# Rescheduling the norm-row matmuls in the memory-value phase and the rotary table computation on VectorE

A Trainium2 kernel in raw Bass, reviewed for correctness before it was run.

## The reference

~~~python
import math
import jax, jax.numpy as jnp
from jax import lax
import numpy as np
D_MODEL = 2048
BATCH = 1
SEQ = 256
DEPTH = 1
N_MEM = 256
D_MIX = D_MODEL
RET_WIDTH = D_MIX // 2
LRU_WIDTH = D_MIX - RET_WIDTH
RET_HEADS = 4
RET_HEAD_DIM = RET_WIDTH // RET_HEADS
RET_CHUNK = 128
ROPE_BASE = 10000.0
LRU_BLOCKS = 8
LRU_BLOCK_DIM = LRU_WIDTH // LRU_BLOCKS
LRU_CONV = 4
LRU_C = 8.0
XA_HEADS = 4
XA_HEAD_DIM = D_MODEL // XA_HEADS
D_FF = 5632
FFN_CONV = 3
EPS = 1e-6
IN_COLS = 4 * RET_WIDTH + 2 * LRU_WIDTH
kernel_name = 'hymba_retention_rglru_block'
def rms_norm(x, g):
    xf = x.astype(jnp.float32)
    y = xf * lax.rsqrt(jnp.mean(xf * xf, axis=-1, keepdims=True) + EPS)
    return (y * g.astype(jnp.float32)).astype(x.dtype)
def causal_dwconv(x, w, b):
    K, C = w.shape
    y = lax.conv_general_dilated(x, w[:, None, :].astype(x.dtype), window_strides=(1,),
                                 padding=((K - 1, 0),), dimension_numbers=('NWC', 'WIO', 'NWC'),
                                 feature_group_count=C)
    return y + b.astype(x.dtype)
def rotary(t, pos):
    half = t.shape[-1] // 2
    inv = ROPE_BASE ** (-jnp.arange(half, dtype=jnp.float32) / half)
    ang = pos.astype(jnp.float32)[..., None] * inv
    cos = jnp.cos(ang)[:, :, None, :]
    sin = jnp.sin(ang)[:, :, None, :]
    t1, t2 = t[..., :half], t[..., half:]
    return jnp.concatenate([t1 * cos - t2 * sin, t1 * sin + t2 * cos], axis=-1)
def retention(q, k, v):
    B, S, H, Dk = q.shape
    Dv = v.shape[-1]
    C = RET_CHUNK
    N = S // C
    log_g = jnp.log(1.0 - 2.0 ** (-5.0 - jnp.arange(H, dtype=jnp.float32)))
    idx = jnp.arange(C, dtype=jnp.float32)
    diff = idx[:, None] - idx[None, :]
    intra = jnp.where(diff >= 0, jnp.exp(log_g[:, None, None] * jnp.maximum(diff, 0.0)), 0.0)
    q_dec = jnp.exp(log_g[:, None] * (idx + 1.0))[None, :, :, None]
    k_dec = jnp.exp(log_g[:, None] * (C - 1.0 - idx))[None, :, :, None]
    chunk_dec = jnp.exp(log_g * C)[None, :, None, None]
    def to_chunks(t):
        return t.reshape(B, N, C, H, t.shape[-1]).transpose(1, 0, 3, 2, 4)
    def step(state, qkv):
        qc, kc, vc = qkv
        s = jnp.einsum('bhid,bhjd->bhij', qc, kc) * intra
        inner = jnp.einsum('bhij,bhje->bhie', s, vc)
        cross = jnp.einsum('bhid,bhde->bhie', qc * q_dec, state)
        state = state * chunk_dec + jnp.einsum('bhjd,bhje->bhde', kc * k_dec, vc)
        return state, inner + cross
    state0 = jnp.zeros((B, H, Dk, Dv), jnp.float32)
    _, out = lax.scan(step, state0, (to_chunks(q), to_chunks(k), to_chunks(v)))
    return out.transpose(1, 0, 3, 2, 4).reshape(B, S, H, Dv)
def rg_lru(u, w_a, b_a, w_x, b_x, lam):
    B, S, W = u.shape
    uf = u.astype(jnp.float32)
    ub = uf.reshape(B, S, LRU_BLOCKS, LRU_BLOCK_DIM)
    r = jax.nn.sigmoid(jnp.einsum('bsnc,ncd->bsnd', ub, w_a.astype(jnp.float32)) + b_a.astype(jnp.float32)).reshape(B, S, W)
    i = jax.nn.sigmoid(jnp.einsum('bsnc,ncd->bsnd', ub, w_x.astype(jnp.float32)) + b_x.astype(jnp.float32)).reshape(B, S, W)
    log_a = LRU_C * r * jax.nn.log_sigmoid(lam.astype(jnp.float32))
    a = jnp.exp(log_a)
    b = jnp.sqrt(-jnp.expm1(2.0 * log_a)) * (i * uf)
    def combine(lhs, rhs):
        a1, b1 = lhs
        a2, b2 = rhs
        return a1 * a2, a2 * b1 + b2
    _, h = lax.associative_scan(combine, (a, b), axis=1)
    return h.astype(u.dtype)
def hybrid_mixer(xn, pos, w_in, ret_g, conv_w, conv_b, w_a, b_a, w_x, b_x, lam, w_out):
    B, S, _ = xn.shape
    h = xn @ w_in
    R, L = RET_WIDTH, LRU_WIDTH
    q, k, v, g, u, y = jnp.split(h, [R, 2 * R, 3 * R, 4 * R, 4 * R + L], axis=-1)
    shp = (B, S, RET_HEADS, RET_HEAD_DIM)
    rq = rotary(q.reshape(shp).astype(jnp.float32), pos)
    rk = rotary(k.reshape(shp).astype(jnp.float32), pos) * (RET_HEAD_DIM ** -0.5)
    rv = v.reshape(shp).astype(jnp.float32)
    ret = retention(rq, rk, rv)
    ret = ret * lax.rsqrt(jnp.mean(ret * ret, axis=-1, keepdims=True) + EPS)
    ret = (ret.reshape(B, S, R) * ret_g.astype(jnp.float32) * jax.nn.silu(g.astype(jnp.float32))).astype(xn.dtype)
    uc = causal_dwconv(u, conv_w, conv_b)
    lru = rg_lru(uc, w_a, b_a, w_x, b_x, lam) * jax.nn.gelu(y)
    return jnp.concatenate([ret, lru], axis=-1) @ w_out
def cross_attend(xn, memn, wq, wk, wv, wo):
    B, S, _ = xn.shape
    M = memn.shape[1]
    q = (xn @ wq).reshape(B, S, XA_HEADS, XA_HEAD_DIM)
    k = (memn @ wk).reshape(B, M, XA_HEADS, XA_HEAD_DIM)
    v = (memn @ wv).reshape(B, M, XA_HEADS, XA_HEAD_DIM)
    scores = jnp.einsum('bshd,bmhd->bhsm', q, k).astype(jnp.float32) * (XA_HEAD_DIM ** -0.5)
    p = jax.nn.softmax(scores, axis=-1).astype(v.dtype)
    o = jnp.einsum('bhsm,bmhd->bshd', p, v).reshape(B, S, XA_HEADS * XA_HEAD_DIM)
    return o @ wo
def conv_ffn(xn, w_up, conv_w, conv_b, w_down):
    h = causal_dwconv(xn @ w_up, conv_w, conv_b)
    a, b = jnp.split(h, 2, axis=-1)
    return (jax.nn.silu(a) * b) @ w_down
def setup_inputs(seed: int = 0) -> dict:
    key = jax.random.key(seed)
    ks = jax.random.split(key, 28)
    f32 = jnp.float32
    def nrm(k, shape, fan_in):
        return jax.random.normal(k, shape, f32) * (fan_in ** -0.5)
    def gain(k, shape):
        return 1.0 + 0.02 * jax.random.normal(k, shape, f32)
    def bias(k, shape):
        return 0.01 * jax.random.normal(k, shape, f32)
    x = jax.random.normal(ks[0], (BATCH, SEQ, D_MODEL), f32)
    mem = jax.random.normal(ks[1], (BATCH, N_MEM, D_MODEL), f32)
    offset = jax.random.randint(ks[2], (BATCH, 1), 0, 4096, dtype=jnp.int32)
    positions = (offset + jnp.arange(SEQ, dtype=jnp.int32)[None, :]).astype(jnp.int32)
    u = jax.random.uniform(ks[12], (DEPTH, LRU_WIDTH), f32, minval=0.9, maxval=0.999)
    a0 = u ** (1.0 / LRU_C)
    rg_lambda = jnp.log(a0) - jnp.log1p(-a0)
    return {
        'x': x,
        'mem': mem,
        'positions': positions,
        'norm1_g': gain(ks[3], (DEPTH, D_MODEL)),
        'w_in': nrm(ks[4], (DEPTH, D_MODEL, IN_COLS), D_MODEL),
        'ret_g': gain(ks[5], (DEPTH, RET_WIDTH)),
        'rg_conv_w': nrm(ks[6], (DEPTH, LRU_CONV, LRU_WIDTH), LRU_CONV),
        'rg_conv_b': bias(ks[7], (DEPTH, LRU_WIDTH)),
        'rg_wa': nrm(ks[8], (DEPTH, LRU_BLOCKS, LRU_BLOCK_DIM, LRU_BLOCK_DIM), LRU_BLOCK_DIM),
        'rg_ba': bias(ks[9], (DEPTH, LRU_BLOCKS, LRU_BLOCK_DIM)),
        'rg_wx': nrm(ks[10], (DEPTH, LRU_BLOCKS, LRU_BLOCK_DIM, LRU_BLOCK_DIM), LRU_BLOCK_DIM),
        'rg_bx': bias(ks[11], (DEPTH, LRU_BLOCKS, LRU_BLOCK_DIM)),
        'rg_lambda': rg_lambda,
        'w_out': nrm(ks[13], (DEPTH, D_MIX, D_MODEL), D_MIX),
        'norm2_g': gain(ks[14], (DEPTH, D_MODEL)),
        'norm_mem_g': gain(ks[15], (DEPTH, D_MODEL)),
        'xa_wq': nrm(ks[16], (DEPTH, D_MODEL, D_MODEL), D_MODEL),
        'xa_wk': nrm(ks[17], (DEPTH, D_MODEL, D_MODEL), D_MODEL),
        'xa_wv': nrm(ks[18], (DEPTH, D_MODEL, D_MODEL), D_MODEL),
        'xa_wo': nrm(ks[19], (DEPTH, D_MODEL, D_MODEL), D_MODEL),
        'norm3_g': gain(ks[20], (DEPTH, D_MODEL)),
        'ffn_w_up': nrm(ks[21], (DEPTH, D_MODEL, 2 * D_FF), D_MODEL),
        'ffn_conv_w': nrm(ks[22], (DEPTH, FFN_CONV, 2 * D_FF), FFN_CONV),
        'ffn_conv_b': bias(ks[23], (DEPTH, 2 * D_FF)),
        'ffn_w_down': nrm(ks[24], (DEPTH, D_FF, D_MODEL), D_FF),
        'final_g': gain(ks[25], (D_MODEL,)),
    }
def reference(x, mem, positions, norm1_g, w_in, ret_g, rg_conv_w, rg_conv_b, rg_wa, rg_ba,
              rg_wx, rg_bx, rg_lambda, w_out, norm2_g, norm_mem_g, xa_wq, xa_wk, xa_wv, xa_wo,
              norm3_g, ffn_w_up, ffn_conv_w, ffn_conv_b, ffn_w_down, final_g):
    for l in range(DEPTH):
        x = x + hybrid_mixer(rms_norm(x, norm1_g[l]), positions, w_in[l], ret_g[l],
                             rg_conv_w[l], rg_conv_b[l], rg_wa[l], rg_ba[l], rg_wx[l], rg_bx[l],
                             rg_lambda[l], w_out[l])
        memn = rms_norm(mem, norm_mem_g[l])
        x = x + cross_attend(rms_norm(x, norm2_g[l]), memn, xa_wq[l], xa_wk[l], xa_wv[l], xa_wo[l])
        x = x + conv_ffn(rms_norm(x, norm3_g[l]), ffn_w_up[l], ffn_conv_w[l], ffn_conv_b[l], ffn_w_down[l])
    return rms_norm(x, final_g)
_drawn_inputs = setup_inputs
def setup_inputs(seed=0):
    import zlib
    import numpy as np
    out = dict(_drawn_inputs(seed))
    spreads = {}
    factors = {'norm1_g': 3.171,
     'ret_g': 6.429,
     'rg_conv_b': 3.195,
     'rg_ba': 8.0,
     'rg_bx': 8.0,
     'norm2_g': 8.0,
     'norm_mem_g': 8.0,
     'norm3_g': 12.353,
     'ffn_conv_b': 24.126,
     'final_g': 7.406}
    for name, (base, spread) in spreads.items():
        noise = np.random.default_rng([zlib.crc32(name.encode()), seed]).standard_normal(out[name].shape)
        drawn = base * np.exp(spread * noise) if base else spread * noise
        out[name] = __import__('jax').numpy.asarray(drawn.astype(out[name].dtype))
    for name, factor in factors.items():
        out[name] = (out[name] * factor).astype(out[name].dtype)
    return out
~~~

## The kernel before

This version deadlocked:

~~~text
DeadlockException: Deadlock detected!
simulate(): machine quiescent with 40 timeline(s) still parked — deadlock:
  core 0 I-114: parked on SemWait { wait: SyncWait { sync_type: semaphore, id: 150, ant_name: Some("lru_lo"), wait_mode: sem_ge_imm, wait_value: Some(8), wait_reg: None }, receive_overhead_ns: 8 }
  core 0 I-214: parked on DeviceAcquire { device: Engine { engine: PE, component: WAIT_STAGE }, role: OTHER, parts: DeviceParts { mask: 65535, mode: 0 } }
  core 0 I-214: parked on SemWait { wait: SyncWait { sync_type: semaphore, id: 129, ant_name: Some("diag_ready"), wait_mode: sem_ge_imm, wait_value: Some(1), wait_reg: None }, receive_overhead_ns: 29 }
  core 0 I-215: parked on DeviceAcquire { device: Engine { engine: PE, component: WAIT_STAGE }, role: OTHER, parts: DeviceParts { mask: 65535, mode: 0 } }
  core 0 I-217: parked on DeviceAcquire { device: Engine { engine: PE, component: WAIT_STAGE }, role: OTHER, parts: DeviceParts { mask: 65535, mode: 0 } }
  core 0 I-218: parked on DeviceAcquire { device: Engine { engine: PE, component: WAIT_STAGE }, role: OTHER, parts: DeviceParts { mask: 65535, mode: 0 } }
  core 0 I-219: parked on DeviceAcquire { device: Engine { engine: PE, component: WAIT_STAGE }, role: OTHER, parts: DeviceParts { mask: 65535, mode: 0 } }
  core 0 I-220: parked on DeviceAcquire { device: Engine { engine: PE, component: WAIT_STAGE }, role: OTHER, parts: DeviceParts { mask: 65535, mode: 0 } }
[cut]
~~~

Parts that the change does not touch are left out, as marked.

~~~python
from contextlib import ExitStack
import numpy as np
import concourse.bass as bass
from concourse import mybir
F32 = mybir.dt.float32
F32R = mybir.dt.float32r
I32 = mybir.dt.int32
ALU = mybir.AluOpType
ACT = mybir.ActivationFunctionType
AX_X = mybir.AxisListType.X
ds = bass.ds
P = 128
D = 2048
T = 256
TT = T // P
KT = D // P
R = 1024
RH = 4
RD = R // RH
LB = 8
XH = 4
XD = D // XH
FF = 5632
EPS = 1e-6
NF = FF // P
GF = 4
NG = NF // GF
CG = 512
NCG = D // CG
C_VM, C_KM = 0, 16
C_YU = C_KM + KT
C_V = C_YU + 16
C_H = C_V + 8
C_OP = C_H + 6 * RH
C_Q = C_OP + 16
C_XO = C_Q + KT
C_F = C_XO + 16
NC = C_F + 2 * NF + NF
W_KM, W_YU, W_H, W_Q, W_F = 0, 16, 32, 56, 72
PAN = 1024
WIDE_ORDER = ((0, 0), (0, 1), (0, 2), (1, 0), (1, 1), (1, 2), (0, 3), (1, 3))
MEM_PIECES = ((0, 2), (2, 4), (4, 8), (8, 12), (12, 16))
O_GM, O_G1, O_G2, O_G3 = 0, KT, 2 * KT, 3 * KT
O_RETG = 4 * KT
O_CW = O_RETG + R // P
O_CB = O_CW + 4 * LB
O_BA, O_BX, O_LAM = O_CB + LB, O_CB + 2 * LB, O_CB + 3 * LB
O_INV = O_LAM + LB
O_FC = O_INV + 1
NCOL = O_FC + 4 * 2 * NF
# ... lines 51 to 71 left out
def build(nc, stream, cols, xin, memin, xt_in, memt_in, pos, gates, decay, ident_in, gfin_in, out):
    with ExitStack() as ctx:
        def sb(name, shape, dt=F32):
            return ctx.enter_context(nc.sbuf_tensor(name, shape, dt))
        def sem(name):
            return ctx.enter_context(nc.semaphore(name))
# ... lines 78 to 109 left out
        xstage = scr[:, 0:2, :]
        row_mem = csr[:, 0, :]
        zout = vm
        ps = ctx.enter_context(nc.psum_tensor("ps", [P, 8, 512], F32))
        bankA, bankB = ps[:, 6, :], ps[:, 7, :]
        raw_landed = [sem(f"raw_landed{i}") for i in range(4)]
        hi_done, lo_done, panels_used = sem("hi_done"), sem("lo_done"), sem("panels_used")
        hl_copied = sem("hl_copied")
        par_in, ident_in_s, pos_in, mask_in, fpar_in = (sem(n) for n in ("par_in", "id_in", "pos_in", "mask_in", "fpar_in"))
# ... lines 119 to 151 left out
        def _(sp):
            for s in range(4):
                sp.dma_start(raw[:, s, :], stream[s]).then_inc(raw_landed[s], 16)
            with sp.Fori(1, NC // 2) as m:
                for s in range(4):
                    sp.wait_ge(lo_done, 4 * m + (s - 3))
                    sp.dma_start(raw[:, s, :], stream[4 * m + s]).then_inc(raw_landed[s], 16)
            for n in range(2):
                for tt in range(TT):
                    sp.wait_ge(out_ready[tt], n + 1)
                    sp.dma_start(out[tt * P:(tt + 1) * P, n * R:(n + 1) * R],
                                 zout[:, tt, n * R:(n + 1) * R]).then_inc(out_sem, 16)
            sp.wait_ge(out_sem, 16 * 2 * TT)
        @block.gpsimd
        def _(pool):
            nc.gpsimd.memset(ones[:], 1.0).then_inc(ones_set, 1)
            pool.wait_ge(lru_lo, LB)
            pool.dma_start(xres[:], xin.rearrange("(t p) d -> p t d", p=P)).then_inc(xres_in, 16)
            pool.dma_start(gfin, gfin_in).then_inc(gfin_sem, 16)
        @block.tensor
        def _(pe):
            def mm(o, l, r, start, stop):
                return nc.tensor.matmul(o, l, r, start=start, stop=stop, skip_group_check=True)
            def narrow(m, pr, lhs, at={}):
                acc = ps[:, 4 + pr, :]
                for s in range(2):
                    pe.wait_ge(lo_done, 4 * m + (2 * pr + s + 1))
                    for k in range(8):
                        kk = 8 * s + k
                        if kk in at:
                            at[kk]()
                        w = slice(k * P, (k + 1) * P)
                        mm(acc, whi[:, 2 * pr + s, w], lhs[:, kk].rearrange("p a b -> p (a b)"), kk == 0, False)
                        last = mm(acc[:, :T], wlo[:, 2 * pr + s, w], lhs[:, kk, 0, :], False, kk == KT - 1)
                    last.then_inc(panels_used, 1)
            def wide(m, pr, lhs, kts, banks, start, stop, mid=None):
                for s in range(2):
                    pe.wait_ge(lo_done, 4 * m + (2 * pr + s + 1))
                    for k in range(2):
                        kt = kts[2 * s + k]
                        w = slice(k * CG, (k + 1) * CG)
                        hi, lo = whi[:, 2 * pr + s, w], wlo[:, 2 * pr + s, w]
                        first, end = start and s + k == 0, stop and s + k == 2
                        for tt in range(TT):
                            x_hi = lhs[:, kt, 0, tt * P:(tt + 1) * P]
                            x_lo = lhs[:, kt, 1, tt * P:(tt + 1) * P]
                            o = ps[:, banks + tt, :]
                            mm(o, x_hi, hi, first, False)
                            mm(o, x_hi, lo, False, False)
                            last = mm(o, x_lo, hi, False, end)
                    last.then_inc(panels_used, 1)
                    if s == 0 and mid:
                        mid()
            def row_of(n):
                pe.wait_ge(diag_ready, n + 1)
                for tt in range(TT):
                    last = mm(bankA[:, tt * P:(tt + 1) * P], ones[:], tmp[:, 6, tt * P:(tt + 1) * P], True, True)
                last.then_inc(row_done, 1)
            def norm_tr(g):
                pe.wait_ge(stage_ready, 2 * g + 2)
                for j in range(4):
                    if j % 2 == 0 and not isinstance(g, int) or g > 0:
                        pe.wait_ge(nt_lo, 4 * g - 2 + j // 2 * 2)
                    bank = bankA if j < 2 else bankB
                    for tt in range(TT):
                        last = nc.tensor.transpose(bank[:, (j % 2) * T + tt * P:(j % 2) * T + (tt + 1) * P],
                                                   stage[:, g % 2, tt, j * P:(j + 1) * P], ident[:])
                    if j % 2:
                        last.then_inc(nt_tr, 1)
            def vm_at(n):
                if n == 3:
                    pe.wait_ge(ones_set, 1)
                    row_of(0)
                elif n == 9:
                    row_of(1)
            for n in range(16):
                g, kp = WIDE_ORDER[n % 8]
                if n in (0, 1, 2, 6):
                    pe.wait_ge(mt_lo, 4 * kp + 4)
                wide(n // 2, n % 2, mixT, range(4 * kp, 4 * kp + 4), 2 * g, kp == 0, kp == 3,
                     (lambda n=n: vm_at(n)) if n in (3, 9) else None)
            with pe.Fori(0, KT // 2) as i:
                for pr in range(2):
                    narrow(C_KM // 2 + i, pr, mixT)
            pe.wait_ge(xt_lo, KT)
            with pe.Fori(0, LB) as n:
                narrow(C_YU // 2 + n, 0, xT)
                narrow(C_YU // 2 + n, 1, xT)
                pe.wait_ge(uc_ready, n + 1)
                pe.wait_ge(gw_in, 16 * n + 16)
                mm(bankA[:, :T], gw[:, :P], scr[:, 3, :], True, True)
                mm(bankA[:, T:], gw[:, P:], scr[:, 3, :], True, True).then_inc(gates_done, 1)
            for n, (g, kp) in enumerate(WIDE_ORDER):
                wide(C_V // 2 + n // 2, n % 2, xT, range(4 * kp, 4 * kp + 4), 2 * g, kp == 0, kp == 3)
            def ret_scores(h):
                pe.wait_ge(qk_ready, 4 * h + 4)
                for e in range(2):
                    mm(bankA[:, :T], scr[:, 2 + e, :P], scr[:, e, :], e == 0, e == 1)
                for e in range(2):
                    last = mm(bankA[:, T:T + P], scr[:, 2 + e, P:], scr[:, e, P:], e == 0, e == 1)
                last.then_inc(s_done, 1)
            def ret_out(h):
                pe.wait_ge(sm_ready, 2 * h + 2)
                v0, v1 = (vbuf[:, jt, ds(h * RD, RD)] for jt in range(2))
                s0 = scr[:, 4:6, :].rearrange("p a b -> p (a b)")
                mm(bankB[:, :RD], s0[:, 0:P], v0, True, True)
                mm(bankB[:, RD:], s0[:, P:2 * P], v0, True, False)
                mm(bankB[:, RD:], s0[:, 2 * P:3 * P], v1, False, True).then_inc(r_done, 1)
            def ret_tr(h1):
                pe.wait_ge(rn_ready, 2 * h1)
                for e in range(2):
                    for it in range(TT):
                        last = nc.tensor.transpose(bankA[:, e * T + it * P:e * T + (it + 1) * P],
                                                   scr[:, 6 + it, e * P:(e + 1) * P], ident[:])
                last.then_inc(t_done, 1)
            def head(h, tail):
                m = C_H // 2 + 3 * h
                narrow(m, 0, xT)
                if tail:
                    ret_tr(h)
                narrow(m, 1, xT)
                narrow(m + 1, 0, xT)
                narrow(m + 1, 1, xT)
                narrow(m + 2, 0, xT)
                ret_scores(h)
                narrow(m + 2, 1, xT)
                ret_out(h)
            head(0, False)
            with pe.Fori(1, RH) as h:
                head(h, True)
            for half in range(2):
                for n, (g, kp) in enumerate(WIDE_ORDER):
                    k0 = (8, 12, 0, 4)[kp]
                    if half == 0 and n == 1:
                        ret_tr(RH)
                    if half == 0:
                        if kp < 2:
                            pe.wait_ge(lru_lo, 4 * kp + 4)
                        else:
                            pe.wait_ge(ret_lo, 4 * (kp - 1))
                    mid = (lambda g=2 * half - 1 + n // 7: norm_tr(g)) if n == 7 or (n == 0 and half) else None
                    wide(C_OP // 2 + 4 * half + n // 2, n % 2, mixT, range(k0, k0 + 4), 2 * g, kp == 0, kp == 3, mid)
            NEXT = {4: lambda: norm_tr(3), 8: lambda: pe.wait_ge(nt_lo, 12), 12: lambda: pe.wait_ge(nt_lo, KT)}
            def scores(h1):
                pe.wait_ge(qT_ready, 4 * h1)
                for tt in range(TT):
                    for f in range(4):
                        last = mm(bankA[:, tt * T:(tt + 1) * T], tmp[:, f, tt * P:(tt + 1) * P],
                                  kT[:, (h1 - 1) * 4 + f, :], f == 0, f == 3)
                last.then_inc(sc_done, 1)
# ... lines 302 to 315 left out
            def attend_tr(h1):
                pe.wait_ge(on0_ready, h1)
                pe.wait_ge(on1_ready, h1)
                for j in range(4):
                    bank = bankA if j < 2 else bankB
                    for tt in range(TT):
                        o = scr[:, 4 + 2 * tt:6 + 2 * tt, :].rearrange("p a b -> p (a b)")
# ... lines 323 to 325 left out
            ATT = (scores, probs_tr, attend, attend_tr)
            pe.wait_ge(nt_lo, 8)
            for j in range(4):
                narrow(C_Q // 2 + j // 2, j % 2, xT, {} if j else NEXT)
            with pe.Fori(1, XH) as h:
                for j in range(4):
                    narrow(C_Q // 2 + 2 * h + j // 2, j % 2, xT, {8: lambda f=ATT[j]: f(h)})
            for half in range(2):
                for n, (g, kp) in enumerate(WIDE_ORDER):
# ... lines 335 to 337 left out
                    if half == 0 and n < 4:
                        mid = lambda f=ATT[n]: f(XH)
                    elif n == 7 or (n == 0 and half):
                        mid = lambda g=4 + 2 * half - 1 + n // 7: norm_tr(g)
                    wide(C_XO // 2 + 4 * half + n // 2, n % 2, mixT, range(4 * kp, 4 * kp + 4), 2 * g, kp == 0, kp == 3, mid)
            def up(m, n=2 * GF, at={}):
                for j in range(n):
                    narrow(m + j // 2, j % 2, xT, {} if j else at)
            def down(m, g, k0=0):
                pe.wait_ge(hh_lo, GF * g)
# ... lines 348 to 350 left out
            NEXT = {4: lambda: norm_tr(7), 8: lambda: pe.wait_ge(nt_lo, KT + 12), 12: lambda: pe.wait_ge(nt_lo, 2 * KT)}
# ... lines 352 to 363 left out
        def _(act):
            ch = Chain(act, chain_a)
            A = nc.scalar.activation
# ... lines 367 to 430 left out
            def sines():
                act.wait_ge(trig_r, 1)
                A(tmp[:, 4, :], tmp[:, 3, :], ACT.Sin).then_inc(trig_s, 1)
                A(tmp[:, 5, :], tmp[:, 3, :], ACT.Sin, scale=0.5).then_inc(trig_s, 1)
            side = {0: lambda: mem_hi(3), 1: lambda: mem_hi(4), 2: mem_squares, 3: load_x_rows, 7: x_squares,
                    8: lambda: sqrt_ms(1), 10: lam_exp, 12: sines}
            for n in range(16):
                step(n // 2, n % 2, None, side.get(n))
            with act.Fori(0, KT // 2) as i:
                def load_x():
                    act.wait_ge(lo_done, 4 * i + (2 * C_KM + 4))
                    act.dma_start(xstage, xt_in[:, ds(2 * i, 2), :]).then_inc(x_in, 16)
                    copy_hl(0)
# ... lines 444 to 450 left out
            with act.Fori(0, LB) as n:
# ... lines 452 to 464 left out
                def y2():
                    act.wait_ge(yn_ready, n + 1)
                    A(gel[:, n, :], scr[:, 6, :], ACT.Gelu_apprx_tanh).then_inc(gel_done, 1)
                step(C_YU // 2 + n, 0, u0, u1)
                step(C_YU // 2 + n, 1, lambda: copy_hl(1), y1, y2)
            ch.leave(LB)
            act.dma_start(dmask[:], decay).then_inc(mask_in, 16)
# ... lines 472 to 479 left out
            for n in range(8):
                if n % 2:
                    step(C_V // 2 + n // 2, 1, None, None, lambda: lru_part(n // 2))
                else:
                    step(C_V // 2 + n // 2, 0, None, lambda: lru_root(n // 2))
            def silus(h1):
# ... lines 486 to 502 left out
            def head(h, tail):
                m, n = C_H // 2 + 3 * h, LB // 2 + h
                step(m, 0, lambda: copy_hl(0), (lambda: silus(h)) if tail else None, (lambda: ret_parts(h)) if tail else None)
                step(m, 1, lambda: copy_hl(1))
                step(m + 1, 0, lambda: copy_hl(0), lambda: lru_root(n))
# ... lines 508 to 526 left out
            def wide_norm(c0, g0, gain, extra, extra2={}):
                for half in range(2):
                    for n in range(8):
                        m, pr, g = c0 // 2 + 4 * half + n // 2, n % 2, g0 + 2 * half + n - 6
                        if n >= 6:
                            if half and n == 7:
                                step(m, pr, lambda: norm_hi(g, gain), lambda: keep(g))
                            else:
                                step(m, pr, None, lambda: norm_hi(g, gain), lambda: keep(g))
                        else:
                            step(m, pr, None, extra.get((half, n)), extra2.get((half, n)))
            wide_norm(C_OP, 0, O_G2, {(0, 0): lambda: silus(RH)}, {(0, 0): lambda: ret_parts(RH)})
# ... lines 539 to 551 left out
            def q_head(h, tail):
                m = C_Q // 2 + 2 * h
                step(m, 0, lambda: copy_hl(0), None if tail else lambda: sqrt_ms(2))
                step(m, 1, lambda: copy_hl(1), (lambda: scale_out(h)) if tail else None)
                step(m + 1, 0, lambda: copy_hl(0), (lambda: out_parts(h)) if tail else None)
                step(m + 1, 1, lambda: copy_hl(1), lambda: exps(h))
            q_head(0, False)
# ... lines 559 to 573 left out
            def pair(m, g, k, hi_now, k0=0):
                u, q = 8 * g + 2 * k, 4 * g + k
                step(m, 0, lambda: copy_hl(0), lambda: last_tap(u, 0), lambda: silu(q))
                step(m, 1, lambda: copy_hl(1), lambda: last_tap(u + 1, 1),
                     (lambda: hidden_hi(q, k, k0)) if hi_now else None)
            act.wait_ge(fpar_in, 16)
            for k in range(GF):
                pair(C_F // 2 + k, 0, k, True)
            with act.Fori(1, NG - 1) as g:
                m = C_F // 2 - 2 + 6 * g
                pair(m, g, 0, False)
                for n in range(NCG):
                    step(m + 1 + n // 2, n % 2, (lambda: hidden_hi(4 * g, 0)) if n == 3 else None)
                for k in range(1, GF):
                    pair(m + 2 + k, g, k, True)
# ... lines 589 to 609 left out
        def _(dve):
            V = nc.vector
            ch = Chain(dve, chain_v)
            def split(m, pr, s):
                dve.wait_ge(hi_done, 4 * m + (2 * pr + s + 5))
                V.tensor_tensor(wlo[:, 2 * pr + s, :], raw[:, 2 * pr + s, :], f32(whi[:, 2 * pr + s, :]),
                                ALU.subtract).then_inc(lo_done, 1)
            def step(m, pr, do0=None, do1=None, do2=None, splits=True):
                dve.wait_ge(panels_used, 4 * m + (2 * pr + 2))
# ... lines 619 to 641 left out
            def diag_of(n, k):
                for tt in range(TT):
                    last = V.tensor_scalar(tmp[:, 6, tt * P:(tt + 1) * P], ident[:], rcol[:, n, tt:tt + 1], None, ALU.mult)
                last.then_inc(diag_ready, 1)
            def read_row(k, dst=row[:]):
                dve.wait_ge(row_done, k + 1)
                V.tensor_copy(dst, bankA[:, :T]).then_inc(row_read, 1)
                dve.wait_ge(row_read, k + 1)
            dve.wait_ge(par_in, 16)
            def mem_lo(r):
                for f in range(*MEM_PIECES[r]):
                    dve.wait_ge(mt_hi, f + 1)
                    V.scalar_tensor_tensor(out=mixT[:, f, 1, :], in0=kT[:, f, :], scalar=par[:, O_GM + f:O_GM + f + 1],
                                           in1=f32(mixT[:, f, 0, :]), op0=ALU.mult, op1=ALU.subtract).then_inc(mt_lo, 1)
            def first(s):
                dve.wait_ge(hi_done, s + 1)
                V.tensor_tensor(wlo[:, s, :], raw[:, s, :], f32(whi[:, s, :]), ALU.subtract).then_inc(lo_done, 1)
            mem_lo(0)
            first(0)
            mem_lo(1)
            first(1)
            mem_lo(2)
            first(2)
            first(3)
            def rms(n):
                dve.wait_ge(ss_done, n + 1)
                mean_of(sm_[:, 2, :])
                inv_root(n)
                dve.wait_ge(ident_in_s, 16)
                if n:
                    dve.wait_ge(row_read, n)
                diag_of(n, n)
            def abs_lambda():
                lam = par[:, O_LAM:O_LAM + LB]
                ch.link(V.tensor_scalar(lg[:, 2, :], lam, -1.0, None, ALU.mult))
                V.tensor_tensor(lg[:, 0, :], lam, lg[:, 2, :], ALU.max).then_inc(lam_e0, 1)
            def log_sigmoid():
                lam = par[:, O_LAM:O_LAM + LB]
                dve.wait_ge(lam_e1, 1)
                ch.link(V.tensor_scalar(lg[:, 2, :], lg[:, 1, :], 2.0, None, ALU.add))
                ch.link(V.reciprocal(lg[:, 3, :], lg[:, 2, :]))
                ch.link(V.tensor_tensor(lg[:, 4, :], lg[:, 1, :], lg[:, 3, :], ALU.mult))
                ch.link(V.tensor_tensor(lg[:, 5, :], lg[:, 4, :], lg[:, 4, :], ALU.mult))
                ch.link(V.tensor_scalar(lg[:, 2, :], lg[:, 5, :], 1.0 / 17, 1.0 / 15, ALU.mult, ALU.add))
                for k in (13, 11, 9, 7, 5, 3, 1):
                    ch.link(V.tensor_tensor(lg[:, 2, :], lg[:, 2, :], lg[:, 5, :], ALU.mult))
                    ch.link(V.tensor_scalar(lg[:, 2, :], lg[:, 2, :], 1.0 / k, None, ALU.add))
                ch.link(V.tensor_tensor(lg[:, 2, :], lg[:, 2, :], lg[:, 4, :], ALU.mult))
                ch.link(V.tensor_scalar(lg[:, 3, :], lam, 0.0, 2.0, ALU.min, ALU.mult))
                ch.link(V.tensor_scalar(lg[:, 2, :], lg[:, 2, :], 4.0, None, ALU.mult))
                V.tensor_scalar(half[:, 0:2 * LB], par[:, O_BA:O_BA + 2 * LB], 0.5, None, ALU.mult)
                V.tensor_scalar(half[:, 2 * LB:], par[:, O_RETG:O_RETG + LB], 0.5, None, ALU.mult)
                V.tensor_tensor(cs[:], lg[:, 3, :], lg[:, 2, :], ALU.subtract).then_inc(halves_set, 1)
                dve.wait_ge(halves_set, 1)
            def angles():
                dve.wait_ge(pos_in, 16)
                ch.link(V.tensor_copy(tmp[:, 0, :], scr[:, 2, :].bitcast(I32)))
                ch.link(V.tensor_scalar(tmp[:, 0, :], tmp[:, 0, :], par[:, O_INV:O_INV + 1], None, ALU.mult))
                ch.link(V.tensor_scalar(tmp[:, 1, :], tmp[:, 0, :], float(np.float32(1 / (2 * np.pi))), ROUND, ALU.mult, ALU.add))
                ch.link(V.tensor_scalar(tmp[:, 1, :], tmp[:, 1, :], -ROUND, None, ALU.add))
                for part in TWO_PI:
                    ch.link(V.scalar_tensor_tensor(out=tmp[:, 0, :], in0=tmp[:, 1, :], scalar=-part, in1=tmp[:, 0, :],
                                                   op0=ALU.mult, op1=ALU.add))
                V.tensor_scalar(tmp[:, 3, :], tmp[:, 0, :], PI_IN, -PI_IN, ALU.min, ALU.max).then_inc(trig_r, 1)
            def cosines():
                dve.wait_ge(trig_s, 2)
                ch.link(V.tensor_tensor(tmp[:, 5, :], tmp[:, 5, :], tmp[:, 5, :], ALU.mult))
                ch.link(V.tensor_scalar(tmp[:, 5, :], tmp[:, 5, :], -2.0, 1.0, ALU.mult, ALU.add))
            def cos_sin():
                V.tensor_tensor(csr[:, 0, :], tmp[:, 5, :], row[:], ALU.mult)
                ch.link(V.tensor_tensor(csr[:, 1, :], tmp[:, 4, :], row[:], ALU.mult))
            TWO_PI = two_pi_parts()
            ROUND = 1.5 * 2.0 ** 23
            PI_IN = float(np.nextafter(np.float32(np.pi), np.float32(0)))
            def vm_out(g):
                for tt in range(TT):
                    V.tensor_scalar(vm[:, tt, g * CG:(g + 1) * CG], ps[:, 2 * (g % 2) + tt, :], rcol[:, 0, tt:tt + 1],
                                    None, ALU.mult)
            side = {0: lambda: mem_lo(3), 1: lambda: mem_lo(4), 3: lambda: rms(0), 4: lambda: read_row(0, row_mem),
                    8: lambda: rms(1), 9: abs_lambda, 10: lambda: read_row(1), 11: log_sigmoid, 12: angles, 13: cosines}
            for n in range(16):
                g = {6: 0, 7: 1, 14: 2, 15: 3}.get(n)
                step(n // 2, n % 2, None if g is None else lambda: vm_out(g), side.get(n))
            ch.enter(0, 2)
            with dve.Fori(0, KT // 2) as i:
                ch.reg = i
                def key(pr):
                    ch.link(narrow_sum(W_KM + 2 * i + pr, pr, tmp[:, pr, :]))
                    V.tensor_tensor(kT[:, 2 * i + pr, :], tmp[:, pr, :], row_mem, ALU.mult)
                def x_lo():
                    dve.wait_ge(xt_hi, 2 * i + 2)
                    lo_tiles(xstage, xT, O_G1, 2 * i, xt_lo)
                step(C_KM // 2 + i, 0, lambda: key(0))
                step(C_KM // 2 + i, 1, lambda: key(1), x_lo)
            ch.leave(KT // 2)
            ch.enter(0, 4)
            with dve.Fori(0, LB) as n:
                ch.reg = n
                def u0():
                    ch.link(narrow_sum(W_YU + 2 * n, 0, tmp[:, 0, :]))
                    V.tensor_tensor(scr[:, 2, :], tmp[:, 0, :], row[:], ALU.mult).then_inc(un_ready, 1)
                def u1():
                    dve.wait_ge(uc0_done, n + 1)
                    for tap in (2, 1, 0):
                        sh = 3 - tap
                        ins = V.scalar_tensor_tensor(out=scr[:, 3, sh:], in0=scr[:, 2, :T - sh],
                                                     scalar=par[:, ds(4 * n + (O_CW + tap), 1)], in1=scr[:, 3, sh:],
                                                     op0=ALU.mult, op1=ALU.add)
                        if tap:
                            ch.link(ins)
                    ins.then_inc(uc_ready, 1)
                def y0():
                    ch.link(narrow_sum(W_YU + 2 * n + 1, 1, tmp[:, 1, :]))
                    V.tensor_tensor(scr[:, 6, :], tmp[:, 1, :], row[:], ALU.mult).then_inc(yn_ready, 1)
                def y1():
                    dve.wait_ge(i_ready, n + 1)
                    dve.wait_ge(uc_ready, n + 1)
                    V.scalar_tensor_tensor(out=lru_gx[:, n, :], in0=scr[:, 5, :], scalar=1.0, in1=scr[:, 3, :],
                                           op0=ALU.add, op1=ALU.mult)
                step(C_YU // 2 + n, 0, u0, u1)
                step(C_YU // 2 + n, 1, y0, y1)
            ch.leave(LB)
            def rotate(d):
                t1, t2, p1, p2 = tmp[:, 0, :], tmp[:, 1, :], scrg[:, 2, :], scrg[:, 3, :]
                V.tensor_tensor(scr[:, d, :], t1, csr[:, 0, :], ALU.mult)
                V.tensor_tensor(p1, t2, csr[:, 1, :], ALU.mult)
                V.tensor_tensor(scr[:, d + 1, :], t1, csr[:, 1, :], ALU.mult)
                ch.link(V.tensor_tensor(p2, t2, csr[:, 0, :], ALU.mult))
                V.tensor_tensor(scr[:, d, :], scr[:, d, :], p1, ALU.subtract).then_inc(qk_ready, 1)
                V.tensor_tensor(scr[:, d + 1, :], scr[:, d + 1, :], p2, ALU.add).then_inc(qk_ready, 1)
            def lru_coef(n):
                ch.link(V.tensor_scalar(tmp[:, 2, :], lru_t[:, n, :], -1.0, 1.0, ALU.mult, ALU.add))
                ch.link(V.reciprocal(tmp[:, 3, :], tmp[:, 2, :]))
                ch.link(V.tensor_scalar(tmp[:, 2, :], tmp[:, 3, :], 2.0, -1.0, ALU.mult, ALU.add))
            def lru_scan(n):
                dve.wait_ge(lru_s, n + 1)
                ch.link(V.tensor_tensor(tmp[:, 3, :], tmp[:, 4, :], tmp[:, 3, :], ALU.mult))
                ch.link(V.tensor_tensor(tmp[:, 3, :], tmp[:, 3, :], lru_gx[:, n, :], ALU.mult))
                ch.link(V.tensor_tensor_scan(lru_t[:, n, :], tmp[:, 2, :], tmp[:, 3, :], 0.0, ALU.mult, ALU.add))
                V.tensor_tensor(tmp[:, 5, :], lru_t[:, n, :], gel[:, n, :], ALU.mult).then_inc(lru_h, 1)
            def lru_split(n):
                dve.wait_ge(lru_hi, n + 1)
                V.tensor_tensor(mixT[:, LB + n, 1, :], tmp[:, 5, :], f32(mixT[:, LB + n, 0, :]), ALU.subtract).then_inc(lru_lo, 1)
            def v_out(g):
                for tt in range(TT):
                    V.tensor_scalar(vbuf[:, tt, g * CG:(g + 1) * CG], ps[:, 2 * g + tt, :], rcol[:, 1, tt:tt + 1],
                                    None, ALU.mult)
            cos_sin()
            for n in range(8):
                do0 = (lambda: v_out(n - 6)) if n >= 6 else None
                if n % 2:
                    step(C_V // 2 + n // 2, 1, do0, lambda: lru_scan(n // 2), lambda: lru_split(n // 2))
                else:
                    step(C_V // 2 + n // 2, 0, do0, lambda: lru_coef(n // 2))
            def mask_scores(h):
                dve.wait_ge(s_done, h + 1)
                s0 = scr[:, 4:6, :].rearrange("p a b -> p (a b)")
                V.tensor_tensor(s0[:, :T], bankA[:, :T], dmask[:, h, :], ALU.mult).then_inc(sm_ready, 1)
                V.tensor_tensor(s0[:, T:T + P], bankA[:, T:T + P], dmask[:, h, :P], ALU.mult).then_inc(sm_ready, 1)
            def ret_mean(h):
                dve.wait_ge(ssr_done, 2 * h + 2)
                V.tensor_scalar(sm_[:, 5, :], sm_[:, 4, :], 1.0 / RD, EPS, ALU.mult, ALU.add).then_inc(msr_ready, 1)
                dve.wait_ge(rtr_ready, h + 1)
                ch.link(V.reciprocal(sm_[:, 7, :], sm_[:, 6, :]))
                for it in range(TT):
                    V.tensor_scalar(scr[:, 6 + it, :], bankB[:, it * RD:(it + 1) * RD], sm_[:, 7, it:it + 1], None,
                                    ALU.mult).then_inc(rn_ready, 1)
            def ret_gate(h1):
                dve.wait_ge(t_done, h1)
                dve.wait_ge(sg_done, 2 * h1)
                for e in range(2):
                    ins = V.scalar_tensor_tensor(out=scrg[:, e, :], in0=scrg[:, 2 + e, :], scalar=1.0, in1=scrg[:, e, :],
                                                 op0=ALU.add, op1=ALU.mult)
                    (ch.link if e else ch.mark)(ins)
                for e in range(2):
                    V.scalar_tensor_tensor(out=scr[:, 6 + e, :], in0=bankA[:, e * T:(e + 1) * T],
                                           scalar=half[:, ds(2 * h1 + (2 * LB - 2 + e), 1)], in1=scrg[:, e, :],
                                           op0=ALU.mult, op1=ALU.mult).then_inc(ret_o, 1)
            def ret_split(h1):
                for e in range(2):
                    dve.wait_ge(ret_hi, 2 * h1 - 1 + e)
                    V.tensor_tensor(mixT[:, 2 * (h1 - 1) + e, 1, :], scr[:, 6 + e, :],
                                    f32(mixT[:, 2 * (h1 - 1) + e, 0, :]), ALU.subtract).then_inc(ret_lo, 1)
            def gate_in(h, e, w, pr):
                ch.link(narrow_sum(w, pr, tmp[:, e, :]))
                V.tensor_tensor(scrg[:, e, :], tmp[:, e, :], row[:], ALU.mult).then_inc(g_ready, 1)
            def head(h, tail):
                m, w, n = C_H // 2 + 3 * h, W_H + 6 * h, LB // 2 + h
                def q1(w, d):
                    ch.link(narrow_sum(w, 1, tmp[:, 1, :]))
                    rotate(d)
                step(m, 0, lambda: ch.mark(narrow_sum(w, 0, tmp[:, 0, :])), (lambda: ret_gate(h)) if tail else None,
                     (lambda: ret_split(h)) if tail else None)
                step(m, 1, lambda: q1(w + 1, 0))
                step(m + 1, 0, lambda: ch.mark(narrow_sum(w + 2, 0, tmp[:, 0, :])), lambda: lru_coef(n))
                step(m + 1, 1, lambda: q1(w + 3, 2))
                step(m + 2, 0, lambda: gate_in(h, 0, w + 4, 0), lambda: (mask_scores(h), lru_scan(n)), lambda: lru_split(n))
                step(m + 2, 1, lambda: gate_in(h, 1, w + 5, 1), None, lambda: ret_mean(h))
            dve.wait_ge(mask_in, 16)
            head(0, False)
            ch.enter(0, 17, 1)
            with dve.Fori(1, RH) as h:
                ch.reg = h
                head(h, True)
            ch.leave(RH)
            def add_stage(g):
                if g >= 2:
                    dve.wait_ge(stage_kept, 4 * (g - 1))
                for tt in range(TT):
                    V.tensor_tensor(stage[:, g % 2, tt, :], ps[:, 2 * (g % 2) + tt, :],
                                    xres[:, tt, (g % 4) * CG:(g % 4 + 1) * CG], ALU.add).then_inc(stage_ready, 1)
            def norm_lo(g, gain):
                for b in range(2):
                    dve.wait_ge(nt_hi, 4 * g + 2 * b + 2)
                    lo_tiles(two((bankA, bankB)[b]), xT, gain, (4 * g + 2 * b) % KT, nt_lo)
            def wide_norm(c0, g0, gain, extra1, extra2):
                for half in range(2):
                    for n in range(8):
                        m, pr, g = c0 // 2 + 4 * half + n // 2, n % 2, g0 + 2 * half + n - 6
                        if half and n == 7:
                            step(m, pr, lambda: (add_stage(g), norm_lo(g, gain)))
                        elif n >= 6:
                            step(m, pr, lambda: add_stage(g), lambda: norm_lo(g, gain))
                        else:
                            step(m, pr, None, extra1.get((half, n)), extra2.get((half, n)))
            def wait_xres():
# ... lines 868 to 898 left out
            def q_head(h, tail):
                m, w = C_Q // 2 + 2 * h, W_Q + 4 * h
                def q(j):
                    narrow_sum(w + j, j % 2, tmp[:, j, :]).then_inc(qT_ready, 1)
                step(m, 0, lambda: q(0), (lambda: copy_probs(h)) if tail else q_scale)
                step(m, 1, lambda: q(1), (lambda: scale_out(h)) if tail else None)
                step(m + 1, 0, lambda: q(2), (lambda: out_split(h)) if tail else None)
                step(m + 1, 1, lambda: q(3), lambda: softmax_max(h))
            q_head(0, False)
# ... lines 908 to 938 left out
            def pair(m, g, k, lo_now, first=None, k0=0):
# ... lines 940 to 947 left out
                step(m, 0, up_a, lambda: taps(u, 0))
                step(m, 1, lambda: up(u + 1, 1, w + 1), b1, (lambda: hidden_lo(q, k, k0)) if lo_now else None)
            def add_down(n):
                for tt in range(TT):
                    x = xres[:, tt, n * CG:(n + 1) * CG]
                    V.tensor_tensor(x, ps[:, 2 * (n % 2) + tt, :], x, ALU.add).then_inc(fin_added, 1)
            def read_row2():
                read_row(2)
            for k in range(GF):
                pair(C_F // 2 + k, 0, k, True, None if k else read_row2)
            ch.enter(0, 20, 1)
            with dve.Fori(1, NG - 1) as g:
# ... lines 960 to 962 left out
                for n in range(NCG):
                    step(m + 1 + n // 2, n % 2, lambda: add_down(n), (lambda: hidden_lo(4 * g, 0)) if n == 3 else None)
                for k in range(1, GF):
                    pair(m + 2 + k, g, k, True)
# ... lines 967 to 1041 left out
def kernel(**inputs):
# ... lines 1043 to 1059 left out
    args = {n: nc.dram_tensor("in_" + n, v.shape, mybir.dt.from_np(v.dtype), kind="ExternalInput").ap()
            for n, v in arrays.items()}
    out = nc.dram_tensor("out_x", (T, D), F32, kind="ExternalOutput").ap()
# ... lines 1063 to 1066 left out
~~~

## The change

The change places the two ones-matrix matmuls that broadcast the memory and input RMS factors into later units of the memory-value projection (units 5 and 10). VectorE can then finish the diagonal tiles they read without the unit that TensorE is stopped in, and the read-back of the memory row moves to step 5 to match. The scaled cosine and sine tables are now formed between the memory-key loop and the LRU loop, after a wait that covers the last key. This frees `tmp` slots 4 and 5 well before the LRU recurrence uses them, and frees the memory row stored in `csr`.

~~~diff
--- before.py
+++ after.py
@@ -218,19 +218,19 @@
                                                    stage[:, g % 2, tt, j * P:(j + 1) * P], ident[:])
                     if j % 2:
                         last.then_inc(nt_tr, 1)
             def vm_at(n):
-                if n == 3:
+                if n == 5:
                     pe.wait_ge(ones_set, 1)
                     row_of(0)
-                elif n == 9:
+                elif n == 10:
                     row_of(1)
             for n in range(16):
                 g, kp = WIDE_ORDER[n % 8]
                 if n in (0, 1, 2, 6):
                     pe.wait_ge(mt_lo, 4 * kp + 4)
                 wide(n // 2, n % 2, mixT, range(4 * kp, 4 * kp + 4), 2 * g, kp == 0, kp == 3,
-                     (lambda n=n: vm_at(n)) if n in (3, 9) else None)
+                     (lambda n=n: vm_at(n)) if n in (5, 10) else None)
             with pe.Fori(0, KT // 2) as i:
                 for pr in range(2):
                     narrow(C_KM // 2 + i, pr, mixT)
             pe.wait_ge(xt_lo, KT)
@@ -716,9 +716,9 @@
             def vm_out(g):
                 for tt in range(TT):
                     V.tensor_scalar(vm[:, tt, g * CG:(g + 1) * CG], ps[:, 2 * (g % 2) + tt, :], rcol[:, 0, tt:tt + 1],
                                     None, ALU.mult)
-            side = {0: lambda: mem_lo(3), 1: lambda: mem_lo(4), 3: lambda: rms(0), 4: lambda: read_row(0, row_mem),
+            side = {0: lambda: mem_lo(3), 1: lambda: mem_lo(4), 3: lambda: rms(0), 5: lambda: read_row(0, row_mem),
                     8: lambda: rms(1), 9: abs_lambda, 10: lambda: read_row(1), 11: log_sigmoid, 12: angles, 13: cosines}
             for n in range(16):
                 g = {6: 0, 7: 1, 14: 2, 15: 3}.get(n)
                 step(n // 2, n % 2, None if g is None else lambda: vm_out(g), side.get(n))
@@ -733,8 +733,10 @@
                     lo_tiles(xstage, xT, O_G1, 2 * i, xt_lo)
                 step(C_KM // 2 + i, 0, lambda: key(0))
                 step(C_KM // 2 + i, 1, lambda: key(1), x_lo)
             ch.leave(KT // 2)
+            dve.wait_ge(lo_done, 2 * (C_YU + 2))
+            cos_sin()
             ch.enter(0, 4)
             with dve.Fori(0, LB) as n:
                 ch.reg = n
                 def u0():
@@ -785,9 +787,8 @@
             def v_out(g):
                 for tt in range(TT):
                     V.tensor_scalar(vbuf[:, tt, g * CG:(g + 1) * CG], ps[:, 2 * g + tt, :], rcol[:, 1, tt:tt + 1],
                                     None, ALU.mult)
-            cos_sin()
             for n in range(8):
                 do0 = (lambda: v_out(n - 6)) if n >= 6 else None
                 if n % 2:
                     step(C_V // 2 + n // 2, 1, do0, lambda: lru_scan(n // 2), lambda: lru_split(n // 2))
~~~

## The check

The check is the build for the chip, then a run in the instruction-level simulator with its race detector on. The run must end, and the outputs must be finite and agree with the reference within bounds. The ways it can end:

A. it passes
B. a data race: two accesses to the same memory (SBUF, PSUM or DRAM) that nothing orders, a PSUM bank conflict among them
C. a semaphore race: a wait that different increments can meet, or an increment or clear that is not ordered with a wait and can change what the wait sees
D. deadlock or hang: instructions wait on each other for ever, whether the build finds the cycle, the simulator stops, or the run times out
E. NaN or inf turns up in an output or on the way
F. wrong values: finite, but they differ from the reference by more than the check allows
G. a read of memory that was never written or still holds another tile's data, or an access out of bounds
H. the build refuses the kernel: no space, an operand or instruction that the hardware rules do not allow, or a check of the builder such as low-precision accumulation
I. the chip stops the program with an error

## The review, before the run

**The old cycle.** With `u = 2m + pr`, DVE step `u` waits for `panels_used >= 2u + 2`. `rms(0)` sits in step 3, so it needs 8. TensorE stopped in unit 3 after its first panel, with `panels_used` at 7, waiting for `diag_ready >= 1`. Neither side could move.

**Row 0 now.** TensorE stops in unit 5 after 11 panels. Step 3 needs 8, so `rms(0)` can run. The first panel of unit 5 needs `lo_done >= 11`. Step `u` splits panels 2u+4 and 2u+5, so step 3 supplies panels 10 and 11. Even if `rms(0)` lies between these two splits, panel 10 is split first, and panel 11 is needed only after the row matmul. `read_row(0, row_mem)` in step 5 waits for 12 panels, which come after `row_of(0)` in TensorE order.

**Row 1.** `row_of(1)` stops in unit 10 at 21 panels. `rms(1)` in step 8 needs 18 panels and `row_read >= 1`, which step 5 gives. `read_row(1)` in step 10 needs 22 panels and `row_done >= 2`, and both follow.

**Bank A and `tmp[:, 6]`.** The second diagonal is written after `dve.wait_ge(row_read, n)`. This puts it after the first row matmul and after the first read of the bank. The wide accumulators use banks 0 to 3, so a row matmul inside a wide unit touches no open group. The first use of `row_mem` is in the key loop, after step 5. `vm_out(0)` in step 6 uses `rcol` from step 3.

**Moved `cos_sin`.** `csr[:, 0]` is also `row_mem`, read by every `key`. The last key step is u = 31, which ends at `lo_done = 2*31 + 6 = 68`. The new wait is `2 * (C_YU + 2) = 68`. `key(1)` is `do0`, issued before those splits, so its read is complete before the overwrite. VectorE's own splits supply the increments, so the wait cannot hang. This explicit wait matters because the Trainium skill's "VectorE: DVE Perf Modes" page says that back-to-back order on that engine does not protect a dependency.

**Inputs of `cos_sin`.** `cosines` waits for `trig_s >= 2` and links its last write. `read_row` waits on its own copy. The key loop writes only `tmp[:, 0:2]`.

**Later writers.** VectorE reuses `tmp[:, 5]` in `lru_scan`. ScalarE appears to write `tmp[:, 4]` in `lru_root`, during the V phase. Reaching that phase needs `lo_done` from LRU-loop steps, which now follow the linked `cos_sin`. In the old position, after the LRU loop, nothing visible held ScalarE back, so the move closes a hazard.

**Chain counts.** The key loop has 2 links per trip, the LRU loop 1+2+1 = 4, and a head with its tail 17. All match the `enter` calls. The extra link falls between `leave` and `enter`, as other links already do before the head loop.

**Other counts.** `xt_lo` reaches 16 over 8 trips. `mt_lo` reaches 12 in step 0, before unit 2 needs it, and 16 in step 1, before unit 6. The `raw`, `whi` and `wlo` slots are guarded by `lo_done` and `panels_used`. `norm_tr` with `norm_lo` at units 7 and 0 makes no cycle, because the panels needed were split two steps earlier.

**Shapes and numerics.** The formulas are unchanged. The cosine table still holds the input row factor, and the memory row is no longer needed by then.

**Least trust.** The bodies of both `step` functions, `Chain`, `mem_squares` and `load_x_rows` are not shown. If the square root for row 0 blocked ScalarE in its step 2, VectorE would starve for `hi_done` before `rms(0)`. The pairing of `x_squares` in 7 with `sqrt_ms(1)` in 8 suggests a safe layout. The old version stopped early, so later races may never have been exercised. Everything visible closes.

A 0.57, B 0.15, C 0.03, D 0.12, E 0.02, F 0.06, G 0.03, H 0.01, I 0.01

Forecast: A

## The result

The version passed the check.

## Why

**The old cycle.** Write u = 2m + pr for a unit. TensorE unit u consumes panels 2u and 2u+1. VectorE step u waits with `dve.wait_ge(panels_used, 4 * m + (2 * pr + 2))`, that is 2u + 2, and splits panels 2u+4 and 2u+5.

In the version before, TensorE ran the first panel of unit 3, raising `panels_used` to 7. It then entered `mid()` and waited in `row_of(0)` at `pe.wait_ge(diag_ready, n + 1)`. VectorE increments `diag_ready` inside `rms(0)`, which is in step 3, and step 3 needs 8. The deadlock report shows I-214 on `diag_ready`, value 1, with later instructions held at the PE wait stage, which agrees with this count.

**Row 0 after the change.** `if n == 5:` puts the row matmul after 11 panels, so step 3 has its 8. Panel 10, the first of unit 5, is split in step 3, so TensorE gets there without step 5. `read_row(0, row_mem)` in step 5 needs 12 panels, which TensorE reaches after issuing the row matmul.

**Row 1 after the change.** `row_of(1)` sits at 21 panels, and `rms(1)` in step 8 needs 18. By the same count the old unit 9, at 19 panels, also cleared 18, so its move looks like slack. Unit 8 would stop at 17 and repeat the old fault (not run).

**Reuse of the diagonal and bank A.** `rms(1)` executes `dve.wait_ge(row_read, n)` before `diag_of` overwrites `tmp[:, 6]`. `row_read` follows the copy from `bankA`, which follows the first row matmul. One chain therefore guards both the tile and the bank. The wide groups use banks 0 to 3, so `bankA`, bank 6, holds no open group. Moving `read_row(0, row_mem)` after `rms(1)` in VectorE order would leave the engine waiting for itself (not run).

**The shared row in `csr`.** `row_mem = csr[:, 0, :]` is read by every `key`, and `cos_sin` overwrites it. The added line `dve.wait_ge(lo_done, 2 * (C_YU + 2))` has C_YU = 32, so it waits for 68. The last key step is u = 31 and its splits end at 68. A value of 66 is already met by step 30 and would not cover the last key. A value of 70 needs step 32, later in the same stream, and would hang. Placing `cos_sin` before the key loop would scale keys by the cosine table. None of these was run.

**`tmp` slots 4 and 5.** `cos_sin` reads them, and `cosines` orders them through `trig_s` and linked instructions. The printed lines of the key loop write only slots 0 and 1 of `tmp`; `lo_tiles` and part of ScalarE's side of that loop are left out. `lru_scan` later reads slot 4, evidently as ScalarE's root, and writes slot 5. With `cos_sin` ahead of the LRU loop, the splits of that loop follow its linked last write, so units fed by them come later.

**Not settled.** Both `step` bodies, apart from the opening wait of VectorE's, `Chain` and `lru_root` are left out. That do0 work precedes the splits, and that ScalarE writes slot 4, are inferences. The earlier run stopped before the old `cos_sin` mattered, so whether that position raced is not shown. The pass covers the whole change and does not single out either half.

## On a chip

The simulator pass shows one set of timings, and no chip run is shown. The semaphore counts worked out above do not depend on engine speed. The "VectorE: DVE Perf Modes" page of the Trainium skill warns that consecutive VectorE instructions do not make a read after a write safe, so the `Chain` links, whose implementation is not shown, carry weight on silicon.

## The review in hindsight

The forecast was right. The deciding step was turning both engines' positions into panel counts: 7 against 8 for the old stop, then 11 against 8 and 21 against 18 for the new ones. The check that 68 is exactly the last key step's final split closed the second risky place.

At least one statement rests on lines that are not printed. The call shows `key(1)` as `do0`, but the review states that it is "issued before those splits" as a fact, although most of the body of VectorE's `step` is among the lines left out. The name and the pass agree with it, but no printed line proves it. The review did list that body under least trust.

It did not mention that the old unit 9 for row 1 already satisfied the counts. By the panel counts, moving row 0 out of unit 3 would break the reported cycle by itself (not run).

## What to carry to other kernels

When one engine stops in the middle of a unit for a value that another engine makes, count all the increments the stopped engine has finished by then and compare them with what the producer waits for before making the value. If nothing else supplies the missing increment, a stop one short is a deadlock, as the earlier run showed. When a buffer's second use moves, recompute the threshold of the wait that guards it: it must include the last reader and must not need an increment that comes later in the waiter's own stream.
